# A change to a kernel

A Trainium2 kernel in raw Bass. Each change is traced through the code before it is run; then its result is given, and at the end why.

## The inputs

From the reference program:

~~~python
D_MODEL = 2048
BATCH = 1
SEQ = 256
DEPTH = 2
N_DIFF_HEADS = 4
DIFF_HEAD_DIM = 128
DIFF_V_DIM = 2 * DIFF_HEAD_DIM
N_DIFF_MAPS = 2 * N_DIFF_HEADS
Q_BLOCK = 128
N_RET_HEADS = 4
RET_KEY_DIM = 256
RET_V_DIM = 256
RET_CHUNK = 128
ROPE_BASE = 10000.0
NUM_BUCKETS = 32
MAX_DISTANCE = 128
POOL_WINDOWS = (2, 4, 8, 16)
N_POOL_GROUPS = 4
POOL_GROUP_DIM = D_MODEL // N_POOL_GROUPS
D_FF = 5632
CONV_WIDTH = 3
EPS = 1e-6
NEG_INF = -1e30
DIFF_QK_WIDTH = N_DIFF_HEADS * 2 * DIFF_HEAD_DIM
DIFF_V_WIDTH = N_DIFF_HEADS * DIFF_V_DIM
RET_QK_WIDTH = N_RET_HEADS * RET_KEY_DIM
RET_V_WIDTH = N_RET_HEADS * RET_V_DIM
IN_SPLITS = (DIFF_QK_WIDTH, DIFF_QK_WIDTH, DIFF_V_WIDTH,
             RET_QK_WIDTH, RET_QK_WIDTH, RET_V_WIDTH, RET_V_WIDTH)
IN_WIDTH = sum(IN_SPLITS)
MIX_WIDTH = DIFF_V_WIDTH + RET_V_WIDTH
N_PAR_LAYERS = (DEPTH + 1) // 2
N_POOL_LAYERS = DEPTH // 2
kernel_name = "hybrid_diffattn_retention_pool_convffn"
_drawn_inputs = setup_inputs
def setup_inputs(seed: int = 0) -> dict:
    key = jax.random.key(seed)
    ks = jax.random.split(key, 20)
    f32 = jnp.float32
    nrm = lambda k, shape, s: jax.random.normal(k, shape, f32) * s
    return {
        "x": nrm(ks[0], (BATCH, SEQ, D_MODEL), 1.0),
        "rel_bias": nrm(ks[1], (NUM_BUCKETS, N_DIFF_MAPS), 0.5),
        "mix_norm": 1.0 + nrm(ks[2], (DEPTH, D_MODEL), 0.02),
        "ffn_norm": 1.0 + nrm(ks[3], (DEPTH, D_MODEL), 0.02),
        "final_norm": 1.0 + nrm(ks[4], (D_MODEL,), 0.02),
        "w_in": nrm(ks[5], (N_PAR_LAYERS, D_MODEL, IN_WIDTH), D_MODEL ** -0.5),
        "w_out": nrm(ks[6], (N_PAR_LAYERS, MIX_WIDTH, D_MODEL), MIX_WIDTH ** -0.5),
        "lam_q1": nrm(ks[7], (N_PAR_LAYERS, DIFF_HEAD_DIM), 0.1),
        "lam_k1": nrm(ks[8], (N_PAR_LAYERS, DIFF_HEAD_DIM), 0.1),
        "lam_q2": nrm(ks[9], (N_PAR_LAYERS, DIFF_HEAD_DIM), 0.1),
        "lam_k2": nrm(ks[10], (N_PAR_LAYERS, DIFF_HEAD_DIM), 0.1),
        "diff_subln": 1.0 + nrm(ks[11], (N_PAR_LAYERS, DIFF_V_DIM), 0.02),
        "pool_w": nrm(ks[12], (N_POOL_LAYERS, N_POOL_GROUPS, POOL_GROUP_DIM, POOL_GROUP_DIM), POOL_GROUP_DIM ** -0.5),
        "pool_scale": 1.0 + nrm(ks[13], (N_POOL_LAYERS, D_MODEL), 0.02),
        "w_up": nrm(ks[14], (DEPTH, D_MODEL, 2 * D_FF), D_MODEL ** -0.5),
        "conv_w": nrm(ks[15], (DEPTH, CONV_WIDTH, 2 * D_FF), CONV_WIDTH ** -0.5),
        "conv_b": nrm(ks[16], (DEPTH, 2 * D_FF), 0.01),
        "w_down": nrm(ks[17], (DEPTH, D_FF, D_MODEL), D_FF ** -0.5),
    }
def setup_inputs(seed=0):
    import zlib
    import numpy as np
    out = dict(_drawn_inputs(seed))
    spreads = {}
    factors = {'ffn_norm': 3.319,
     'final_norm': 2.865,
     'lam_k1': 3.146,
     'lam_q2': 3.07,
     'diff_subln': 5.341,
     'pool_scale': 4.934,
     'conv_b': 6.905}
    for name, (base, spread) in spreads.items():
        noise = np.random.default_rng([zlib.crc32(name.encode()), seed]).standard_normal(out[name].shape)
        drawn = base * np.exp(spread * noise) if base else spread * noise
        out[name] = __import__('jax').numpy.asarray(drawn.astype(out[name].dtype))
    for name, factor in factors.items():
        out[name] = (out[name] * factor).astype(out[name].dtype)
    return out
~~~

## The kernel

This version passes the check below. Parts that the changes do not touch are left out, as marked.

~~~python
import math
from contextlib import ExitStack
import concourse.bass as bass
from concourse import mybir
ALU = mybir.AluOpType
ACT = mybir.ActivationFunctionType
AX = mybir.AxisListType
F32 = mybir.dt.float32
F32R = mybir.dt.float32r
P = 128
EPS = 1e-6
LAM_INIT = 0.8 - 0.6 * math.exp(-0.3 * 0)
# ... lines 13 to 15 left out
KT = 4
def trunk_kernel(nc, xT, rel_bias, norm_g, w_in, w_out, lam, subln, pool_w, pool_scale,
                 w_up, conv, w_down, bucket_onehot, rot_cos, rot_sin, decay, pool_matrix, ident_in, flip_in, outT):
    D, S = xT.shape
    DT = D // P
    DEPTH = w_up.shape[0]
    FF = w_down.shape[1]
    FT = FF // P
    COLS = KT * P
    PAIRS = FF // COLS
    DN_UNITS = FF // COLS
    DN_GROUPS = D // COLS
# ... lines 28 to 41 left out
    ACC_AT = {a[2]: i for i, a in enumerate(ACCS)}
# ... lines 43 to 47 left out
    U_UP = [U_OUT + 16, 0]
    U_DN = [U_UP[0] + 8 * PAIRS, 0]
    U_POOL = U_DN[0] + DN_UNITS * DN_GROUPS
    U_UP[1] = U_POOL + 4
    U_DN[1] = U_UP[1] + 8 * PAIRS
    G_OUT = ACC_OUT[-1]
    G_UP = [G_OUT + 4, 0]
    G_DN = [G_UP[0] + 2 * PAIRS, 0]
    G_POOL = G_DN[0] + DN_GROUPS
    G_UP[1] = G_POOL + 4
    G_DN[1] = G_UP[1] + 2 * PAIRS
    DN_USES = [(DN_UNITS - s + RAW_SLOTS - 1) // RAW_SLOTS for s in range(RAW_SLOTS)]
# ... lines 60 to 63 left out
    R_POOL = [n + DN_GROUPS * m for n, m in zip(R_DN[0], DN_USES)]
# ... lines 65 to 84 left out
    TURN = 32
    TAIL = 3
# ... lines 87 to 89 left out
    with ctx:
# ... lines 91 to 99 left out
        sqt = sb("sqt", [P, 4, S])
# ... lines 101 to 153 left out
        ps = ctx.enter_context(nc.psum_tensor("ps", [P, 8, 512], F32))
        def sem(name):
            return ctx.enter_context(nc.semaphore(name))
# ... lines 157 to 165 left out
        w_used = sem("w_used")
# ... lines 167 to 200 left out
        head_kept = sem("head_kept")
        squares_hi = sem("squares_hi")
        squares_lo = sem("squares_lo")
        ones_rounded = sem("ones_rounded")
        ssq_mm = sem("ssq_mm")
        ssq_kept = sem("ssq_kept")
        head_rms = sem("head_rms")
        head_rstd = sem("head_rstd")
        gated_r = sem("gated_r")
        ret_normed = sem("ret_normed")
        mix_f32 = sem("mix_f32")
        mix_hi = sem("mix_hi")
        mix_lo = sem("mix_lo")
        x_half = sem("x_half")
        m_turned = sem("m_turned")
        m_first = sem("m_first")
        m_in = [sem(f"m_in{i}") for i in range(4)]
        x_turned = sem("x_turned")
        half_in = sem("half_in")
        rows_turned = sem("rows_turned")
        quad_there = [sem(f"quad_there{i}") for i in range(4)]
        half_sum = sem("half_sum")
        u_ready = sem("u_ready")
        rows_sent = sem("rows_sent")
        first_turned = sem("first_turned")
        first_there = [sem(f"first_there{i}") for i in range(4)]
        v_there = [sem(f"v_there{i}") for i in range(4)]
        rows_out = sem("rows_out")
        quad_in = [sem(f"quad_in{i}") for i in range(4)]
        y0 = sem("y0")
        y1 = sem("y1")
        y2 = sem("y2")
        silu_done = sem("silu_done")
        gated = sem("gated")
        act_hi = sem("act_hi")
        act_lo = sem("act_lo")
        z_ready = sem("z_ready")
        pooled_mm = sem("pooled_mm")
        weighted = sem("weighted")
        x_rows = sem("x_rows")
        x_there = [sem(f"x_there{i}") for i in range(4)]
# ... lines 242 to 247 stand in the diff
        token_rstd = sem("token_rstd")
        rstd_mm = sem("rstd_mm")
        rstd_copied = sem("rstd_copied")
        scaler = sem("scaler")
        columns_mm = sem("columns_mm")
        columns_out = sem("columns_out")
        out_ready = sem("out_ready")
        out_pool = sem("out_pool")
        out_done = sem("out_done")
        turned_u = sqt[:, :, :].rearrange("p q e -> p (q e)")
        quads_u = sqacc[:, :, :].rearrange("p q e -> p (q e)")
        turned_f = heads[:, 0:4, :].rearrange("p q e -> p (q e)")
        quads_f = heads[:, 4:8, :].rearrange("p q e -> p (q e)")
        turned_v = yv[:, :, :].rearrange("p q e -> p (q e)")
        quads_v = yg[:, :, :].rearrange("p q e -> p (q e)")
        turned_m = qb[0][:, :, :].rearrange("p q e -> p (q e)")
        quads_m = qb[1][:, :, :].rearrange("p q e -> p (q e)")
        x_turned_rows = yv[:, :, :].rearrange("p q e -> p (q e)")
        x_tok = x[:, 12:16, :].rearrange("p q e -> p (q e)")
        y_tok = u[:, :, :].rearrange("p (t k) s -> p t (k s)", t=2)
        LAST_BANK = 4 - 4 * ((G_DN[1] + 3) % 2)
        token = [slice(t * P, (t + 1) * P) for t in range(2)]
        RSTD_BANKS = ((5 - LAST_BANK, 3 + LAST_BANK),
                      (2 + LAST_BANK, 4 - LAST_BANK))
        def tail_weights(i):
            if i == TAIL - 1:
                return hi, lo
            return h[:, 8 * i:8 * i + KT, :], h[:, 8 * i + KT:8 * i + 2 * KT, :]
        rstd_b = rstd[:, 0:S]
        rstd_2 = rstd_b.unsqueeze(1).to_broadcast([P, 2, S])
        rstd_4 = rstd_b.unsqueeze(1).to_broadcast([P, 4, S])
        def acc_banks(i):
            return ps[:, 2 * (i % 2):2 * (i % 2) + 2, :]
        def by_block(view):
            return view.rearrange("p t (b s) -> p t b s", b=2)
        def mirrored(view):
            return by_block(view)[:, :, :, ::-1]
        def acc_out(i):
            G, t, _, _ = ACCS[i]
            return gate[:, 4 * (G - 12) + t:4 * (G - 12) + t + 2, :]
        def wide_bank(G):
            return 4 - 4 * (G % 2)
# ... lines 290 to 295 left out
        def _(sp):
# ... lines 297 to 304 left out
            def send_rows(rows, there=None, fetched=0):
# ... lines 306 to 308 left out
                sp.dma_start(row_store, rows).then_inc(rows_sent, 16)
# ... lines 310 to 384 left out
            for l in range(DEPTH):
# ... lines 386 to 402 left out
                def down_unit(g, j):
                    unit(wdn, KT * j, bass.ds(g * COLS, COLS), U_DN[l], j % 4,
                         g * (DN_UNITS * KT) + free_at(U_DN[l], j))
                if l == 1:
                    for g in range(2):
                        for j in range(DN_UNITS):
                            down_unit(g, j)
                            if g == 1 and j == 4:
                                sp.wait_ge(x_rows, 1)
                                for b in range(4):
                                    for q in range(4):
                                        sp.dma_start(x_tok[b * TURN:(b + 1) * TURN, q * S:(q + 1) * S],
                                                     x_turned_rows[q * TURN:(q + 1) * TURN, b * S:(b + 1) * S]
                                                     ).then_inc(x_there[b], 16)
                with sp.Fori(2 * l, DN_GROUPS) as g:
                    for j in range(DN_UNITS):
# ... lines 419 to 422 left out
                sp.dma_start(out_k[:, 4 * g:4 * g + 4, token[t]], src).then_inc(out_done, 16)
            for t in range(2):
                sp.wait_ge(out_ready, 2 * t + 1)
                rows_out_of(t, 0)
                sp.wait_ge(out_ready, 2 * t + 2)
                rows_out_of(t, 1)
                sp.wait_ge(out_pool, t + 1)
                rows_out_of(t, 2)
            sp.wait_ge(out_done, 16 * 7)
        @block.tensor
        def _(pe):
            def wide_unit(n, base, bank, first, last, moving, ready=None, in_rows=None):
                for kt in range(KT):
                    pe.wait_ge(lo_done, base + KT * n + kt + 1)
                    if ready is not None:
                        ready(kt)
                    mv = moving(kt)
                    def wide(m):
                        pe.matmul(ps[:, bank + m, :], hi[:, kt, m * P:(m + 1) * P], mv, start=first and kt == 0,
                                  stop=False, skip_group_check=True)
                    def narrow(m):
                        return pe.matmul(ps[:, bank + m, S:2 * S], lo[:, kt, m * P:(m + 1) * P], mv[:, 0:S],
                                         start=False, stop=last and kt == KT - 1, skip_group_check=True)
                    if in_rows is None or kt in in_rows:
                        for row in (0, 2):
                            wide(row)
                            wide(row + 1)
                            narrow(row)
                            mm = narrow(row + 1)
                    else:
                        for m in range(4):
                            wide(m)
                            mm = narrow(m)
                    mm.then_inc(w_used, 1)
            def opening(j):
                return (0, 3) if j == 0 else ()
            def base_sums(bank):
                pe.wait_ge(sq_added, SQ_BASE[5])
                pe.wait_ge(evacuated, G_DN[1] + 3)
                for t in range(2):
                    mm = pe.matmul(ps[:, bank, t:t + 1], sqacc[:, 0, token[t]], ones[:, 0:1], start=t == 0, stop=True,
                                   skip_group_check=True)
# ... lines 465 to 470 stand in the diff
                            base_sums(bank)
                        for kt in range(KT):
                            if not t:
                                pe.wait_ge(lo_done, KT * (n + i) + kt + 1)
                            k = KT * (DN_UNITS - TAIL + i) + kt
                            xh, xl = act[:, k, t * P:(t + 1) * P], act[:, k, S + t * P:S + (t + 1) * P]
                            pe.matmul(acc[:, t, :], xh, w_high[:, kt, :], start=False, stop=False, skip_group_check=True)
                            pe.matmul(acc[:, t, :], xh, w_low[:, kt, :], start=False, stop=False, skip_group_check=True)
                            mm = pe.matmul(acc[:, t, :], xl, w_high[:, kt, :], start=False,
                                           stop=i == TAIL - 1 and kt == KT - 1, skip_group_check=True)
                            if t and (i, kt) == NORM_AT:
                                spread_rstd(0)
                    mm.then_inc(tail_mm, 1)
                turn_columns(0, bank + 2)
                spread_rstd(1)
                turn_columns(1, bank + 2)
            def spread_rstd(t):
                pe.wait_ge(token_rstd, t + 1)
                for b in RSTD_BANKS[t]:
# ... lines 490 to 495 stand in the diff
                                   start=m == 0, stop=True, skip_group_check=True)
                mm.then_inc(columns_mm, 1)
            def half_unit(n, acc, first, last, j, ready):
                for kt in range(KT):
                    pe.wait_ge(lo_done, KT * n + kt + 1)
                    ready(kt)
                    for a in range(2):
                        mv = h[:, 8 * j + 2 * kt + a, :]
                        for m in range(2):
                            c = slice(a * HALF + m * P, a * HALF + (m + 1) * P)
                            pe.matmul(acc[:, m, :], hi[:, kt, c], mv, start=first and kt == 0 and a == 0, stop=False,
                                      skip_group_check=True)
                        for m in range(2):
                            c = slice(a * HALF + m * P, a * HALF + (m + 1) * P)
                            mm = pe.matmul(acc[:, m, S:2 * S], lo[:, kt, c], mv[:, 0:S], start=False,
                                           stop=last and kt == KT - 1 and a == 1, skip_group_check=True)
                    mm.then_inc(w_used, 1)
            def first_unit(n, acc):
                for kt in range(KT):
                    t = KT * n + kt
                    pe.wait_ge(hi_done, t + 1)
                    pe.wait_ge(h_hi, t + 1)
                    for b in range(2):
                        pe.matmul(acc[:, b, :], h[:, t, b * P:(b + 1) * P], hi[:, kt, :], start=t == 0, stop=False,
                                  skip_group_check=True)
                    pe.wait_ge(lo_done, t + 1)
                    for b in range(2):
                        pe.matmul(acc[:, b, :], h[:, t, b * P:(b + 1) * P], lo[:, kt, :], start=False, stop=False,
                                  skip_group_check=True)
                    pe.wait_ge(h_lo, t + 1)
                    for b in range(2):
                        mm = pe.matmul(acc[:, b, :], h[:, t, S + b * P:S + (b + 1) * P], hi[:, kt, :], start=False,
                                       stop=n == 3 and kt == KT - 1, skip_group_check=True)
                    mm.then_inc(w_used, 1)
            def token_unit(n, acc, first, last, j, ready=None, src=h, base=0):
                for kt in range(KT):
                    pe.wait_ge(lo_done, base + KT * n + kt + 1)
                    if ready is not None:
                        ready(kt)
                    for t in range(2):
                        xh = src[:, KT * j + kt, t * P:(t + 1) * P]
                        xl = src[:, KT * j + kt, S + t * P:S + (t + 1) * P]
# ... lines 538 to 542 left out
                    mm.then_inc(w_used, 1)
# ... lines 544 to 569 left out
            def attend(a):
# ... lines 571 to 576 left out
                rows = amT[:, :].rearrange("p (b c s) -> p c b s", b=4, c=3)[:, :, ::-1, ::-1]
                for t in range(2):
                    c = slice((a % 2) * HEAD_V + t * P, (a % 2) * HEAD_V + (t + 1) * P)
                    o = ps[:, 7, t * S:(t + 1) * S]
                    pe.matmul(o[:, 0:P], v[:, 0, c], rows[:, 2], start=t == 0, stop=True,
                              skip_group_check=True)
                    pe.matmul(o[:, P:2 * P], v[:, 0, c], rows[:, 0], start=False, stop=False, skip_group_check=True)
                    mm = pe.matmul(o[:, P:2 * P], v[:, 1, c], rows[:, 1], start=False, stop=True,
# ... lines 585 to 663 left out
            for g in range(4):
                G = G_OUT + g
# ... lines 666 to 669 left out
                for j in range(4):
                    def mixed_tile(kt, j=j):
                        pe.wait_ge(mix_lo, (KT * j + kt) // 2 + 1)
                    if g < 2:
                        token_unit(U_OUT + 4 * g + j, ps[:, wide_bank(G):wide_bank(G) + 2, :], j == 0, j == 3, j,
                                   mixed_tile if g == 0 else None, mixed)
                    else:
                        wide_unit(U_OUT + 4 * g + j, 0, wide_bank(G), j == 0, j == 3, lambda kt: mixed[:, KT * j + kt, :],
                                  None, opening(j))
            for l in range(DEPTH):
# ... lines 680 to 708 left out
                def up(i, first):
                    for gt in range(2):
                        G = G_UP[l] + gt
                        pe.wait_ge(evacuated, i * 2 + G - (2 if first and gt == 0 and l == 1 else 1))
                        for j in range(UP_UNITS):
                            def split(kt):
                                pe.wait_ge(h_lo, H_BASE[2 * l + 1] + KT * j + kt + 1)
                            token_unit(U_UP[l] + 4 * gt + j, ps[:, wide_bank(G):wide_bank(G) + 2, :], j == 0,
# ... lines 717 to 719 left out
                            if first and gt == 1 and j == 0:
                                sum_squares(2 * l + 1, wide_bank(G_UP[l]) + 3)
# ... lines 722 to 725 left out
                for g in range(DN_GROUPS):
                    G = G_DN[l] + g
                    pe.wait_ge(evacuated, G - 1)
                    for j in range(DN_UNITS):
                        n, whole = U_DN[l] + DN_UNITS * g + j, j == DN_UNITS - 1
                        pe.wait_ge(act_lo, l * PAIRS + j + 1)
                        if l == 1 and g == DN_GROUPS - 1 and j == DN_UNITS - TAIL:
                            pe.wait_ge(act_lo, (l + 1) * PAIRS)
                            tail_units(n, ps[:, wide_bank(G):wide_bank(G) + 2, :], wide_bank(G + 1))
                            break
                        if l == 1 or g < DN_GROUPS - 1:
                            token_unit(n, ps[:, wide_bank(G):wide_bank(G) + 2, :], j == 0, whole, j, None, act)
                        else:
                            wide_unit(n, 0, wide_bank(G), j == 0, whole, lambda kt: act[:, KT * j + kt, :], None, opening(j))
        @block.scalar
        def _(sc_e):
            a_ = nc.scalar
            def w_hi(n, base, slot, uses, between=None, out=hi, behind=1):
                sc_e.wait_ge(raw_full[slot], uses)
                for kt in range(KT):
                    if n:
                        sc_e.wait_ge(w_used, base + KT * (n - behind) + (kt + 1 if out is hi else 0))
                    a_.activation(out[:, kt, :], raw[:, slot, kt, :], ACT.Copy).then_inc(hi_done, 1)
                    if between is not None:
                        between(kt)
            def h_one(g, m, gain):
                t = g * 4 + m
                a_.activation(h[:, t, 0:S], x[:, t, :], ACT.Copy, scale=gains[:, gain, t:t + 1]).then_inc(h_hi, 1)
# ... lines 754 to 768 left out
            def square(n, g):
# ... lines 770 to 773 left out
                dst = sqt if g else sqacc
                a_.activation(dst[:, :, :], x[:, 4 * g:4 * g + 4, :], ACT.Square).then_inc(sq_ready, 1)
            def root(n, bank):
                sc_e.wait_ge(norm_sum, n + 1)
                w = NORM_COLS[n]
                a_.activation(rms[:, w], ps[:, bank, w], ACT.Sqrt, scale=1.0 / D, bias=eps[:, :]).then_inc(rms_done, 1)
            def exps(a):
                sc_e.wait_ge(negmaxed, a + 1)
                for b, cols in enumerate((slice(0, S), slice(S, S + P))):
                    for m in range(2):
                        i = 2 * b + m
                        a_.activation(sc[:, m, cols], sc[:, m, cols], ACT.Exp, bias=negmx[:, i:i + 1],
                                      accum_out=den[:, i:i + 1]).then_inc(exped, 1)
            def keep_head(n):
# ... lines 788 to 791 left out
                a_.activation(heads[:, 2 * i:2 * i + 2, :], ps[:, 7, :].rearrange("p (t s) -> p t s", t=2),
# ... lines 793 to 795 left out
                a_.activation(sqo[:, :, :], ps[:, 7, :].rearrange("p (t s) -> p t s", t=2),
                              ACT.Square).then_inc(head_kept, 1)
            def round_squares(n):
# ... lines 799 to 801 left out
                a_.activation(sq_hi[:, :], sqo[:, 0, :], ACT.Copy).then_inc(squares_hi, 1)
            def head_root(lo_h, hi_h):
                sc_e.wait_ge(ssq_kept, hi_h)
                c = slice(lo_h % 4, lo_h % 4 + hi_h - lo_h)
                a_.activation(ssq[:, c, :], ssq[:, c, :], ACT.Sqrt, scale=1.0 / HEAD_V, bias=eps[:, :]).then_inc(head_rms, 1)
            def first_half_in(i):
                _, _, n, units = ACCS[i]
                sc_e.wait_ge(w_used, KT * (n + units))
                a_.activation(acc_out(i), acc_banks(i)[:, :, 0:S], ACT.Copy).then_inc(half_in, 1)
            def ret_gate(g):
                sc_e.wait_ge(evacuated, G_OUT - 1 + g)
                a_.activation(gate[:, 4 * g:4 * g + 4, :], gate[:, 4 * g:4 * g + 4, :], ACT.Silu).then_inc(gated_r, 1)
            def mixed_hi(n):
                sc_e.wait_ge(mix_f32, 2 * (n + 1))
                a_.activation(mixed[:, 2 * n:2 * n + 2, 0:S], mt[:, :, :], ACT.Copy).then_inc(mix_hi, 1)
# ... lines 817 to 819 left out
            a_.activation(spare[:, :], eps[:, :], ACT.Copy)
            for n in range(2):
                for kt in range(KT):
# ... lines 823 to 826 left out
                    if n:
                        sc_e.wait_ge(w_used, kt + 1)
                    a_.activation(hi[:, kt, :], raw[:, n, kt, :], ACT.Copy).then_inc(hi_done, 1)
# ... lines 830 to 833 left out
            for n in range(2, 4):
                sc_e.wait_ge(x_in[n], 16)
                for kt in range(KT):
                    h_one(n, kt, 0)
                    sc_e.wait_ge(w_piece(n, kt), 16)
                    sc_e.wait_ge(w_used, KT * (n - 1) + kt + 1)
                    a_.activation(hi[:, kt, :], raw[:, n, kt, :], ACT.Copy).then_inc(hi_done, 1)
            def beside_hi(n):
                def between(kt):
# ... lines 843 to 856 left out
                    if n in (8, 33, 54):
                        a_.activation(spare[:, :], eps[:, :], ACT.Exp if n == 8 else ACT.Sqrt if n == 33 else ACT.Silu)
                    if n == 9:
                        sc_e.wait_ge(lam_sum, 1)
                        a_.activation(lamp[:, 2:4], ps[:, 5, 0:2], ACT.Exp).then_inc(lam_exp, 1)
# ... lines 862 to 865 left out
            for n in range(4, U_OUT):
# ... lines 867 to 873 left out
                if n == 7:
                    root(0, 7)
                    sc_e.wait_ge(strip_mm, 1)
                    a_.activation(strip, ps[0:BD, 4, 0:SPAN], ACT.Copy).then_inc(strip_sb, 1)
# ... lines 878 to 918 left out
            def conv0(q, i, l, gt, ms=range(4)):
                y = yg if gt else yv
                sc_e.wait_ge(u_ready, q + 1)
                for m in ms:
                    t = i * 4 + gt * FT + m
                    a_.activation(y[:, m, :], u[:, m, :], ACT.Identity, scale=cw[:, l, bass.ds(t, 1), 2],
# ... lines 925 to 935 left out
            def silu(q):
                sc_e.wait_ge(y2, q * 4 + 4)
                a_.activation(yg[:, :, :], yg[:, :, :], ACT.Silu).then_inc(silu_done, 1)
            def act_hi_pair(p, i):
                sc_e.wait_ge(gated, p + 1)
                a_.activation(act[:, bass.ds(i * 4, 4), 0:S], yg[:, :, :], ACT.Copy).then_inc(act_hi, 1)
            sc_e.wait_ge(table_in, 16 * N_TABLE)
            for l in range(DEPTH):
                if l == 1:
                    def project_out(g, ts=range(2)):
                        sc_e.wait_ge(w_used, KT * (U_POOL + g + 1))
                        if g == 3:
                            sc_e.wait_ge(pooled_mm, 1)
                        for t in ts:
                            a_.activation(z_of[g][:, t, :], ps[:, POOL_BANKS[g] + t, :], ACT.Copy,
                                          scale=rstd[:, S + t:S + t + 1]).then_inc(z_ready, 1)
                    def last_squares(kt):
                        if kt == 1:
                            sc_e.wait_ge(evacuated, G_DN[0] + 4)
# ... lines 955 to 990 left out
                def v_windows(i, peel):
                    q = i * 2 + (l * 2 * PAIRS - 1)
                    for j in up_windows(i, 0, peel):
                        if peel:
# ... lines 995 to 999 left out
                            if j == 3:
                                if l == 1:
                                    square(3, 2)
                                a_.activation(spare[:, :], eps[:, :], ACT.Sqrt)
# ... lines 1004 to 1008 left out
                def g_windows(i, peel):
                    q = i * 2 + (l * 2 * PAIRS)
                    for j in up_windows(i, 1, peel):
# ... lines 1012 to 1018 left out
                        if j == 1 and peel:
                            root(2 * l + 1, wide_bank(G_UP[l]) + 3)
# ... lines 1021 to 1023 left out
                g_windows(0, True)
                a_.activation(spare[:, :], eps[:, :], ACT.Silu)
                with sc_e.Fori(1, PAIRS) as i:
                    v_windows(i, False)
                    g_windows(i, False)
                q = (l + 1) * 2 * PAIRS - 1
                for j in range(DN_UNITS):
                    spread = None
                    if j in (0, 4):
                        spread = lambda kt: conv0(q - 1 if j == 0 else q, PAIRS - 1, l, j // 4, [kt])
                    if j == 2:
                        spread = lambda kt: quads_back(16 * ((l + 1) * (2 * PAIRS - 1)), kt)
                    w_hi(U_DN[l] + j, 0, j % 4, 16 * (R_DN[l][j % 4] + j // 4 + 1), spread)
                    if j == 0:
                        rows_away(G_DN[l] - 1)
                    if j == 6:
                        silu(q)
                    if j == 7:
                        act_hi_pair((l + 1) * PAIRS - 1, PAIRS - 1)
                def weigh(kt, g):
                    t = 4 * g - 4 + kt
                    sc_e.wait_ge(sq_ready, 4 * 4 + g)
                    a_.activation(x[:, t, :], x[:, t, :], ACT.Copy, scale=gains[:, 4, t:t + 1]).then_inc(weighted, 1)
                for g in range(1, DN_GROUPS):
                    for j in range(DN_UNITS):
                        s = j % 4
                        between = None
                        if j == 6 and l == 0:
                            between = lambda kt: h_one(g - 1, kt, 2)
                        if j == 7 and l == 0 and g == 3:
                            a_.activation(spare[:, :], eps[:, :], ACT.Sqrt)
                        if j == 6 and l == 1:
                            between = lambda kt: weigh(kt, g)
                        i = j - (DN_UNITS - TAIL)
                        if l == 1 and g == DN_GROUPS - 1 and i >= 0:
                            w_hi(U_DN[l] + j, g * (DN_UNITS * KT), s, (g * DN_USES[s] + (R_DN[l][s] + j // 4 + 1)) * 16,
                                 between, tail_weights(i)[0], TAIL)
                            continue
                        w_hi(U_DN[l] + j, g * (DN_UNITS * KT), s, (g * DN_USES[s] + (R_DN[l][s] + j // 4 + 1)) * 16,
                             between)
                        if j == 5:
                            sc_e.wait_ge(evacuated, g + G_DN[l])
# ... lines 1066 to 1073 stand in the diff
                a_.activation(rms[:, t:t + 1], rms[:, 6 + t:7 + t], ACT.Sqrt, scale=1.0 / D,
                              bias=rms[:, 4 + t:5 + t]).then_inc(token_rms, 1)
            def copy_rstd(t):
                sc_e.wait_ge(rstd_mm, 2 * t + 2)
                bank = RSTD_BANKS[t][1]
                a_.activation(rstd[:, token[t]], ps[:, bank, 0:P], ACT.Copy).then_inc(rstd_copied, 1)
            def weigh_columns(t, ms=range(4)):
                sc_e.wait_ge(columns_mm, t + 1)
                for m in ms:
                    a_.activation(yg[:, m, token[t]], ps[:, wide_bank(G_DN[1] + 4) + 2 + t, m * P:(m + 1) * P], ACT.Copy,
                                  scale=gains[:, 4, 12 + m:13 + m]).then_inc(columns_out, 1)
            token_root(0)
            copy_rstd(0)
            token_root(1)
            weigh_columns(0, (0, 1))
            copy_rstd(1)
            weigh_columns(0, (2, 3))
            weigh_columns(1)
            sc_e.wait_ge(columns_out, 8)
            sc_e.dma_start(outT.rearrange("(k p) s -> p k s", p=P)[:, 12:16, :], yg[:, :, :]).then_inc(out_done, 16)
        @block.vector
        def _(ve):
            def w_lo(n, base, slot, kts=range(KT), between=None, halves=(hi, lo)):
                for kt in kts:
                    ve.wait_ge(hi_done, base + KT * n + kt + 1)
                    ve.tensor_tensor(halves[1][:, kt, :], raw[:, slot, kt, :], halves[0][:, kt, :].bitcast(F32),
                                     ALU.subtract).then_inc(lo_done, 1)
                    if between is not None:
                        between(kt)
            def add_squares(n, g):
                ve.wait_ge(sq_ready, 4 * n + g + 1)
                if g > 1:
                    ve.wait_ge(sq_added, SQ_BASE[n] + g - 1)
                ve.tensor_tensor(sqacc[:, :, :], sqacc[:, :, :], sqt[:, :, :], ALU.add).then_inc(sq_added, 1)
            def fold_squares(n):
                ve.wait_ge(sq_added, SQ_BASE[n] + SQ_GROUPS[n] - 1)
                ve.tensor_tensor(sqacc[:, 0:2, :], sqacc[:, 0:2, :], sqacc[:, 2:4, :], ALU.add).then_inc(sq_added, 1)
                ve.wait_ge(sq_added, SQ_BASE[n] + SQ_GROUPS[n])
                ve.tensor_tensor(sqacc[:, 0, :], sqacc[:, 0, :], sqacc[:, 1, :], ALU.add).then_inc(sq_added, 1)
            def fold_last(step):
                if step == 0:
                    ve.wait_ge(sq_ready, 4 * 3)
                    ve.tensor_tensor(sqt[:, 0:2, :], sqt[:, 0:2, :], sqt[:, 2:4, :], ALU.add).then_inc(sq_added, 1)
                if step == 1:
                    ve.wait_ge(sq_added, SQ_BASE[3] - 2)
                    ve.tensor_tensor(sqt[:, 0, :], sqt[:, 0, :], sqt[:, 1, :], ALU.add).then_inc(sq_added, 1)
                if step == 2:
                    ve.wait_ge(sq_added, SQ_BASE[3] - 1)
                    ve.tensor_tensor(sqacc[:, 0, :], sqacc[:, 0, :], sqt[:, 0, :], ALU.add).then_inc(sq_added, 1)
# ... lines 1123 to 1139 left out
            def take_out(i):
# ... lines 1141 to 1143 left out
                if kind == "t":
                    ve.wait_ge(w_used, KT * (n + units))
# ... lines 1146 to 1154 left out
                ve.tensor_tensor(dst, dst, acc[:, :, S:2 * S], ALU.add).then_inc(half_sum, 1)
                ve.wait_ge(half_sum, halves)
                ve.tensor_tensor(dst, dst, rstd_2, ALU.mult).then_inc(evacuated, 1)
            def turn_first_rows():
                ve.wait_ge(w_used, KT * 4)
                rows = acc_banks(0).rearrange("p t (m q f) -> p q (t m) f", m=4, q=4)
                ve.transpose(turned_f.rearrange("p (q k s) -> p q k s", q=4, k=8), rows).then_inc(first_turned, 1)
            def turn_rows(G):
                ve.wait_ge(w_used, KT * (4 * G + 4))
                rows = acc_banks(ACC_AT[4 * G]).rearrange("p t (m q f) -> p q (t m) f", m=4, q=4)
                ve.transpose(turned_u.rearrange("p (q k s) -> p q k s", q=4, k=8), rows).then_inc(rows_turned, 1)
# ... lines 1166 to 1180 left out
            def softmax_front(a):
# ... lines 1182 to 1186 left out
                ve.scalar_tensor_tensor(sc[:, :, 0:S], ps[:, 4:6, 0:S], QK_SCALE, bias[:, 2 * a:2 * a + 2, :],
                                        ALU.mult, ALU.add).then_inc(biased, 1)
                ve.scalar_tensor_tensor(sc[:, :, S:S + P], ps[:, 4:6, S:S + P], QK_SCALE, bias[:, 2 * a:2 * a + 2, P:2 * P],
                                        ALU.mult, ALU.add).then_inc(biased, 1)
# ... lines 1191 to 1195 left out
            def softmax_back(a):
# ... lines 1197 to 1208 left out
                for b, cols in enumerate((slice(0, S), slice(S, S + P))):
                    ve.scalar_tensor_tensor(am[:, cols], sc[:, 1, cols], rden[:, 2 * b + 1:2 * b + 2], am[:, cols],
                                            ALU.mult, ALU.add).then_inc(map2, 1)
# ... lines 1212 to 1217 left out
            def fold_head(n):
                ve.wait_ge(head_kept, 2 * (n + 1))
                ve.tensor_tensor(sqo[:, 0, :], sqo[:, 0, :], sqo[:, 1, :], ALU.add).then_inc(sqo_folded, 1)
# ... lines 1221 to 1268 left out
            def rotate(n, step):
# ... lines 1270 to 1289 left out
                if step == 5:
                    ve.tensor_tensor(second, rot[:, 2], second, ALU.add).then_inc(rotated, 1)
            def turn_mixed(g):
                ve.wait_ge(w_used, KT * (U_OUT + 4 * (g + 1)))
                b = wide_bank(G_OUT + g)
                rows = ps[:, b:b + 2, :].rearrange("p t (m q f) -> p q (t m) f", m=4, q=4)
                ve.transpose(turned_m.rearrange("p (q k s) -> p q k s", q=4, k=8), rows).then_inc(m_turned, 1)
            def add_turned_mixed(g, t):
# ... lines 1298 to 1301 left out
                ve.tensor_tensor(xs, quads, xs, ALU.add).then_inc(evacuated if t else m_first, 1)
            def add_mixed(g):
                ve.wait_ge(w_used, KT * (U_OUT + 4 * (g + 1)))
                b, xs = wide_bank(G_OUT + g), x[:, 4 * g:4 * g + 4, :]
                ve.tensor_tensor(xs, ps[:, b:b + 4, 0:S], xs, ALU.add).then_inc(x_half, 1)
                ve.wait_ge(x_half, g - 1)
                ve.tensor_tensor(xs, ps[:, b:b + 4, S:2 * S], xs, ALU.add).then_inc(evacuated, 1)
# ... lines 1309 to 1352 left out
            for n in range(4, U_OUT):
# ... lines 1354 to 1369 left out
                if n == 9:
# ... lines 1371 to 1373 left out
                    ve.tensor_scalar(lamv[:, 0:1], lamv[:, 1:2], -LAM_INIT, None, ALU.add).then_inc(lam_done, 1)
# ... lines 1375 to 1427 left out
            def turn_first(l):
                ve.wait_ge(w_used, KT * (U_UP[l] + 4))
                if l:
                    ve.wait_ge(act_hi, PAIRS)
                b = wide_bank(G_UP[l])
                rows = ps[:, b:b + 2, :].rearrange("p t (m q f) -> p q (t m) f", m=4, q=4)
                ve.transpose(turned_v.rearrange("p (q k s) -> p q k s", q=4, k=8), rows).then_inc(evacuated, 1)
# ... lines 1435 to 1445 left out
            def turn_up(unit_end, Gp):
                ve.wait_ge(w_used, unit_end)
                b = wide_bank(Gp)
                rows = ps[:, b:b + 2, :].rearrange("p t (m q f) -> p q (t m) f", m=4, q=4)
                ve.transpose(turned_u.rearrange("p (q k s) -> p q k s", q=4, k=8), rows).then_inc(evacuated, 1)
# ... lines 1451 to 1460 left out
            def tap1(q, i, l, gt, ms=range(4)):
                y = yg if gt else yv
                for m in ms:
                    t = i * 4 + gt * FT + m
                    ve.wait_ge(y0, q * 4 + m + 1)
                    ve.scalar_tensor_tensor(y[:, m, 1:S], u[:, m, 0:S - 1], cw[:, l, bass.ds(t, 1), 1], y[:, m, 1:S],
                                            ALU.mult, ALU.add).then_inc(y1, 1)
            def tap0(q, i, l, gt, ms=range(4)):
                y = yg if gt else yv
                for m in ms:
                    t = i * 4 + gt * FT + m
                    ve.wait_ge(y1, q * 4 + m + 1)
                    ve.scalar_tensor_tensor(y[:, m, 2:S], u[:, m, 0:S - 2], cw[:, l, bass.ds(t, 1), 0], y[:, m, 2:S],
                                            ALU.mult, ALU.add).then_inc(y2, 1)
# ... lines 1475 to 1482 left out
            def turn_down(l, g, step):
                ve.wait_ge(w_used, KT * (U_DN[l] + DN_UNITS * (g + 1)))
                b, tok, feat = wide_bank(G_DN[l] + g), step // 4 * TURN, step % 4 * TURN
                rows = ps[tok:tok + TURN, b:b + 2, :].rearrange("p t (m f) -> p t m f", m=4)[:, :, :, feat:feat + TURN]
                cols = u[feat:feat + TURN, :, :].rearrange("p m (t s) -> p t m s", t=2)[:, :, :, tok:tok + TURN]
                ve.transpose(cols, rows).then_inc(x_turned, 1)
            def add_turned(l, g):
                xs = x[:, 4 * g:4 * g + 4, :]
                ve.wait_ge(x_turned, 16 * (3 * l + g + 1))
                ve.tensor_tensor(xs, u[:, :, :], xs, ALU.add).then_inc(evacuated, 1)
            def add_down(l, g):
                ve.wait_ge(w_used, KT * (U_DN[l] + DN_UNITS * (g + 1)))
                b, xs = wide_bank(G_DN[l] + g), x[:, 4 * g:4 * g + 4, :]
                ve.tensor_tensor(xs, ps[:, b:b + 4, 0:S], xs, ALU.add).then_inc(x_half, 1)
                ve.wait_ge(x_half, 2 + l + 1)
                ve.tensor_tensor(xs, ps[:, b:b + 4, S:2 * S], xs, ALU.add).then_inc(evacuated, 1)
            for l in range(DEPTH):
                if l == 1:
                    def pool_out(g):
                        ve.wait_ge(pooled_mm, g + 1)
                        b = POOL_BANKS[g]
                        for m in range(4):
                            t = 4 * g + m
                            last = ve.scalar_tensor_tensor(x[:, t, :], ps[:, b + m // 2, (m % 2) * S:(m % 2 + 1) * S],
                                                         pscale[:, t:t + 1], x[:, t, :], ALU.mult, ALU.add)
# ... lines 1508 to 1570 left out
                        if j == 3:
                            scale_turned(q, i * 32 + 16 * (l * (2 * PAIRS - 1)))
                            act_lo_pair(i + (l * PAIRS - 1), i - 1)
                v_windows(0, True)
                g_first()
                with ve.Fori(1, PAIRS) as i:
                    v_windows(i, False)
                    g_windows(i)
                q = (l + 1) * 2 * PAIRS - 1
                for j in range(DN_UNITS):
                    w_lo(U_DN[l] + j, 0, j % 4)
                    if j == 0:
                        turn_up(KT * U_DN[l], G_DN[l] - 1)
                    if j == 1:
                        tap1(q - 1, PAIRS - 1, l, 0)
                    if j == 2:
                        tap0(q - 1, PAIRS - 1, l, 0)
                    if j == 3:
                        scale_turned(q, 16 * ((l + 1) * (2 * PAIRS - 1)))
                    if j == 5:
                        tap1(q, PAIRS - 1, l, 1)
                        tap0(q, PAIRS - 1, l, 1)
                    if j == 6:
                        gate_values((l + 1) * PAIRS - 1)
                    if j == 7:
                        act_lo_pair((l + 1) * PAIRS - 1, PAIRS - 1)
                for g in range(1, DN_GROUPS):
                    for j in range(DN_UNITS):
                        between = None
                        if 1 <= j <= 4:
                            between = lambda kt: turn_down(l, g - 1, 4 * (j - 1) + kt)
                        if j == 7 and l == 0:
                            between = lambda kt: h_lo_group(2, g - 1, 2, [kt])
                        tail = l == 1 and g == DN_GROUPS - 1 and j >= DN_UNITS - TAIL
                        w_lo(U_DN[l] + DN_UNITS * g + j, 0, j % 4, between=between,
                             halves=tail_weights(j - (DN_UNITS - TAIL)) if tail else (hi, lo))
                        if j == 4:
                            add_turned(l, g - 1)
                        if j == 8 and g > 1:
                            add_squares(2 * l + 2, g - 1)
                        if j == 9 and g == 3:
                            fold_squares(2 * l + 2)
# ... lines 1613 to 1624 stand in the diff
                ve.wait_ge(token_rstd, t + 1)
                ve.tensor_scalar(yv[:, t, 0:P], ident[:, :], rms[:, 2 + t:3 + t], None, ALU.mult).then_inc(scaler, 1)
            def scale_columns(t, g):
                ve.wait_ge(rstd_mm, 2 * t + 1)
                ve.wait_ge(weighted, 12)
# ... lines 1630 to 1645 stand in the diff
        @block.gpsimd
        def _(pool_e):
            g_ = nc.gpsimd
            pool_e.wait_ge(weighted, 12)
            for t in range(2):
                pool_e.wait_ge(rstd_copied, t + 1)
                g_.tensor_tensor(x[:, 8:12, token[t]], x[:, 8:12, token[t]],
                                 rstd[:, token[t]].unsqueeze(1).to_broadcast([P, 4, P]), ALU.mult).then_inc(out_pool, 1)
def _constants(S):
    import numpy as np
    nb, max_dist, span = 32, 128, 384
    dist = 255 - np.arange(span)
    d = np.maximum(dist, 0)
    large = 16 + (np.log(np.maximum(d, 1).astype(np.float32) / np.float32(16)) / np.float32(math.log(max_dist / 16))
                  * np.float32(nb - 16)).astype(np.int32)
    bucket = np.where(d < 16, d, np.minimum(large, nb - 1))
    onehot = np.zeros((nb + 1, span), np.float32)
    onehot[bucket[dist >= 0], np.nonzero(dist >= 0)[0]] = 1.0
    onehot[nb, dist < 0] = -1e30
    inv_freq = (1.0 / (np.float32(10000.0) ** np.linspace(0.0, 1.0, 128, dtype=np.float32))).astype(np.float32)
    ang = inv_freq[:, None] * np.arange(S, dtype=np.float32)[None, :]
    g = 1.0 - 2.0 ** (-5.0 - np.arange(4.0))
    rel = np.arange(S)[None, None, :] - np.arange(128)[:, None, None]
    decay = np.where(rel >= 0, g[None, :, None] ** np.maximum(rel, 0), 0.0) / 16.0
    lag = np.arange(S)[None, :] - np.arange(S)[:, None]
    pool = np.stack([((lag >= 0) & (lag < w)) / np.minimum(np.arange(1, S + 1), w)[None, :] - (lag == 0)
                     for w in POOL_WINDOWS], axis=1).astype(np.float32)
    return {
        "bucket_onehot": onehot,
        "rot_cos": np.cos(ang.astype(np.float64)).astype(np.float32),
        "rot_sin": np.sin(ang.astype(np.float64)).astype(np.float32),
        "decay": decay.astype(np.float32),
        "pool_matrix": np.concatenate([pool[:128], pool[128:, :, 128:]], axis=2),
        "ident": np.eye(128, dtype=np.float32),
    }
def kernel(**inputs):
    import numpy as np
    import concourse.bacc as _bacc
    from concourse.bass_utils import run_bass_kernel_spmd as _run
    a = {k: np.asarray(v) for k, v in inputs.items()}
    depth = a["w_up"].shape[0]
    S = a["x"].shape[1]
# ... lines 1688 to 1723 left out
~~~

## The check

Each version is built for the chip and then run in the instruction-level simulator with its race detector on. The run must end, and the outputs must be finite and agree with the reference within bounds. A version can fail by a data race, a semaphore race, a deadlock, NaN or inf, wrong values, a read of memory that it has not written, or a refusal by the build. The simulator fills memory that was never written with NaN and refuses most reads of bytes that still belong to an earlier tile.

## Change 1, to the kernel above

~~~diff
--- before.py
+++ after.py
@@ -242,6 +242,7 @@
         tail_mm = sem("tail_mm")
         base_mm = sem("base_mm")
         base_ready = sem("base_ready")
+        rows_seeded = sem("rows_seeded")
         rows_added = sem("rows_added")
         rows_squared = sem("rows_squared")
         token_rms = sem("token_rms")
@@ -465,6 +466,8 @@
                 mm.then_inc(base_mm, 1)
             def tail_units(n, acc, bank):
                 for t in range(2):
+                    if t:
+                        pe.wait_ge(rows_seeded, 1)
                     for i in range(TAIL):
                         w_high, w_low = tail_weights(i)
                         if not t and i == TAIL - 1:
@@ -490,6 +493,7 @@
                     pe.matmul(ps[:, b, 0:P], rms[:, 2 + t:3 + t].to_broadcast([P, P]), ident[:, :], start=True,
                               stop=True, skip_group_check=True).then_inc(rstd_mm, 1)
             def turn_columns(t, bank):
+                pe.wait_ge(rows_added, t + 1)
                 pe.wait_ge(scaler, t + 1)
                 for m in range(4):
                     mm = pe.matmul(ps[:, bank + t, m * P:(m + 1) * P], y_tok[:, t, m * P:(m + 1) * P], yv[:, t, 0:P],
@@ -1066,8 +1070,12 @@
                             square(2 * l + 2, g - 1)
             a_.activation(spare[:, :], eps[:, :], ACT.Sqrt)
             def token_root(t):
-                sc_e.wait_ge(rows_added, t + 1)
-                a_.activation(sqt[:, 2 * t:2 * t + 2, :].rearrange("p k s -> p (k s)"), y_tok[:, t, :], ACT.Square,
+                if t:
+                    sc_e.wait_ge(tail_mm, 2)
+                else:
+                    sc_e.wait_ge(rows_added, 1)
+                y = ps[:, wide_bank(G_DN[1] + 3) + 1, :] if t else y_tok[:, 0, :]
+                a_.activation(sqt[:, 2 * t:2 * t + 2, :].rearrange("p k s -> p (k s)"), y, ACT.Square,
                               accum_out=rms[:, 6 + t:7 + t]).then_inc(rows_squared, 1)
                 sc_e.wait_ge(rows_squared, t + 1)
                 sc_e.wait_ge(base_ready, 1)
@@ -1613,12 +1621,21 @@
                         if l == 1 and g == 1 and j == 0:
                             ve.transpose(x_turned_rows.rearrange("p (b k c) -> p b k c", b=4, k=8),
                                          x[:, 12:16, :].rearrange("p m (t b s) -> p b (m t) s", t=2, b=4)).then_inc(x_rows, 1)
-            def add_rows(t):
-                ve.wait_ge(tail_mm, t + 1)
-                rows = ps[:, wide_bank(G_DN[1] + 3) + t, :].rearrange("p (m q c) -> p q m c", m=4, q=4)
-                old = x_tok.rearrange("p (q m t c) -> p t q m c", q=4, m=4, t=2)[:, t]
-                ve.tensor_tensor(y_tok[:, t, :].rearrange("p (m q c) -> p q m c", m=4, q=4), rows, old,
-                                 ALU.add).then_inc(rows_added, 1)
+            def old_rows(t):
+                return x_tok.rearrange("p (q m t c) -> p t q m c", q=4, m=4, t=2)[:, t]
+            def sums(t):
+                return ps[:, wide_bank(G_DN[1] + 3) + t, :]
+            def by_quarter(rows):
+                return rows.rearrange("p (m q c) -> p q m c", m=4, q=4)
+            def seed_rows():
+                ve.wait_ge(w_used, KT * (U_DN[1] + DN_UNITS * DN_GROUPS - TAIL))
+                ve.tensor_tensor(by_quarter(sums(1)), by_quarter(sums(1)), old_rows(1), ALU.add).then_inc(rows_seeded, 1)
+            def add_rows():
+                ve.wait_ge(tail_mm, 1)
+                ve.tensor_tensor(by_quarter(y_tok[:, 0, :]), by_quarter(sums(0)), old_rows(0), ALU.add).then_inc(rows_added, 1)
+            def keep_rows():
+                ve.wait_ge(rows_squared, 2)
+                ve.tensor_copy(y_tok[:, 1, :], sums(1)).then_inc(rows_added, 1)
             def token_inverse(t):
                 ve.wait_ge(token_rms, t + 1)
                 ve.reciprocal(rms[:, 2 + t:3 + t], rms[:, t:t + 1]).then_inc(token_rstd, 1)
@@ -1630,16 +1647,17 @@
                 bank = RSTD_BANKS[t][0]
                 xs = x[:, 4 * g:4 * g + 4, token[t]]
                 ve.tensor_tensor(xs, ps[:, bank, 0:P].unsqueeze(1).to_broadcast([P, 4, P]), xs, ALU.mult).then_inc(out_ready, 1)
+            for b in range(4):
+                ve.wait_ge(x_there[b], 64)
+            seed_rows()
             ve.wait_ge(base_mm, 1)
             ve.tensor_scalar(rms[:, 4:6], ps[:, wide_bank(G_DN[1] + 4), 0:2], 1.0 / D, EPS, ALU.mult, ALU.add
                              ).then_inc(base_ready, 1)
-            for b in range(4):
-                ve.wait_ge(x_there[b], 64)
-            add_rows(0)
+            add_rows()
             token_inverse(0)
             scale_columns(0, 0)
             scale_columns(0, 1)
-            add_rows(1)
+            keep_rows()
             token_inverse(1)
             scale_columns(1, 0)
             scale_columns(1, 1)
~~~

### Trace

1. The hunks in order.
- Hunk 1: new semaphore `rows_seeded`.
- Hunk 2: in `tail_units`, PE waits on `rows_seeded >= 1` before the t=1 matmuls into `acc[:, 1, :]`.
- Hunk 3: `turn_columns(t)` gains `pe.wait_ge(rows_added, t + 1)`.
- Hunk 4: `token_root(1)` waits on `tail_mm >= 2` instead of `rows_added >= 2` and squares PSUM bank `wide_bank(G_DN[1] + 3) + 1` instead of `y_tok[:, 1, :]`.
- Hunk 5: `add_rows(t)` splits into `seed_rows` (PSUM += `x_tok`, in place), `add_rows` (t=0 only), and `keep_rows` (copy PSUM to `y_tok[:, 1, :]` after `rows_squared >= 2`).
- Hunk 6: the `x_there` waits and `seed_rows()` move ahead of the `base_mm` wait; `keep_rows()` replaces `add_rows(1)`.

2. Constants. D=2048, COLS=512, DN_UNITS=PAIRS=11, DN_GROUPS=4, TAIL=3. The tail is group G = G_DN[1]+3, units j=8,9,10. Call b = `wide_bank(G)`, which equals `LAST_BANK`, 4 or 0; b' = `wide_bank(G + 1)` is the other. `acc` is banks b (t=0) and b+1 (t=1). `base_sums` writes b', `turn_columns` writes b'+2 and b'+3. `RSTD_BANKS` is ((b'+1, b+3), (b+2, b')): for b=4, ((1,7),(6,0)); for b=0, ((5,3),(2,4)). None of these is b+1.

3. Does the seed start after the earlier matmuls into b+1 complete? `seed_rows` waits on `w_used >= KT * (U_DN[1] + 44 - 3)`. Group 3 runs `token_unit` with n = U_DN[1]+33+j for j=0..7, last n = U_DN[1]+40, each adding 4 to `w_used` on the last matmul of a kt. After it the count is 4·(U_DN[1]+41), the value waited on. The tail matmuls increment `tail_mm`, not `w_used`, so that value is also final and no later increment can meet the wait. The Trainium skill, "TensorE: Matmul & The Clock Gate", states that matmuls start and end in program order, so the increment covers both t of unit 40.

4. Does the seed collide with PE? While it runs, PE can be in the t=0 tail (bank b) or `base_sums` (bank b'). The t=1 matmuls into b+1 sit behind `pe.wait_ge(rows_seeded, 1)`, incremented on the seed instruction itself. ScalarE touches b+1 only after `tail_mm >= 2`. No second engine is in bank b+1 during the seed.

5. Do the t=1 tail matmuls add onto the seeded data? All carry `start=False`. The Trainium skill, "PSUM — Partial Sum Buffer", states that VectorE writes leave the written-bits alone, that such a matmul adds where the bit is set, and warns that a `first_mm` in the same bank clears the bits. Units j=0..7 wrote bank b+1; the lines of `token_unit` that issue them are left out, but the call passes `ps[:, b:b+2, :]` with first = `j == 0`, and the tail lines write 128 partitions × 512 columns of `acc[:, t, :]`. Between unit 40 and the end of the t=1 tail, the starts printed are `base_sums` (b') and `spread_rstd(0)` (b'+1, b+3). Neither clears b+1. The bank ends with the sum of 11 units plus the old rows, the value `add_rows(1)` formed, in another order of fp32 addition.

6. Operand legality. The seed has one PSUM tensor input and one SBUF input, and an fp32 PSUM output with the same pattern as its PSUM input; that page allows at most one PSUM tensor input and 4-byte writes. Shapes are [128,4,4,32] on all three: 512 = 4·4·32, and `x_tok` 1024 = 4·4·2·32. The in-place op is exact overlap, and with PSUM operands no two-port mode applies. The ScalarE Square reads [128,512] fp32 of PSUM into `sqt[:, 2:4, :]`, 512 elements. `keep_rows` copies [128,512] from PSUM to SBUF, fp32.

7. Who writes `x_tok` before the seed reads it? The 16 DMAs at g=1, j=4, four per `x_there[b]`, 64 each. The four waits now stand before `seed_rows`, each at the full count.

8. Deadlock test. VectorE reaches the seed after its last `w_lo` (j=10 of g=3) and `fold_squares` at j=9. Those need `hi_done` for the tail units; ScalarE's tail `w_hi` waits on `w_used >= base + KT*(n-3) + ...`; for j=10, with `out is hi`, that is 4·(U_DN[1]+40)+kt+1, at most 4·(U_DN[1]+41), reached in step 3. So the seed depends on nothing behind `rows_seeded`. The chain afterwards: `base_mm`, `base_ready`, `tail_mm`=1, `add_rows` (`rows_added`=1), `token_root(0)` (`rows_squared`=1, `token_rms`=1), `token_inverse(0)`, `spread_rstd(0)` within the t=1 loop, `scale_columns(0, ·)`.

9. The t=1 chain. One `mm.then_inc(tail_mm, 1)` per t gives 2 after t=1. ScalarE passes `copy_rstd(0)` (`rstd_mm`=2), then squares and sets `rows_squared`=2. PE `turn_columns(0)` needs `rows_added`=1 and `scaler`=1, both already set. VectorE `keep_rows` needs `rows_squared`=2, then `token_inverse(1)` needs `token_rms`=2, which ScalarE gives without further VectorE work. `spread_rstd(1)` and `turn_columns(1)` (`rows_added`=2, `scaler`=2) follow. No cycle forms.

10. ScalarE read against VectorE read of b+1. Reads by two engines in one bank also collide. `keep_rows` waits on `rows_squared >= 2`, which the Square of t=1 increments on completion. The Square itself waits on `tail_mm >= 2`, after PE's last write, which was after `rows_seeded`. The order is seed, PE, ScalarE, VectorE, each link a semaphore. No printed line writes b+1 later (step 2).

11. Waits lost with `add_rows(1)`. Its `ve.wait_ge(tail_mm, 2)` is gone; `keep_rows` inherits it through `rows_squared`. The ScalarE wait `rows_added >= 2` is gone; it formerly lay on one chain to PE's read of `y_tok[:, 1, :]` through `scaler`, and hunk 3 adds a direct wait for that read. It also ordered the write of `sqt[:, 2:4, :]` after `add_squares` read `sqt` at j=8; ScalarE has already passed `rows_added >= 1` in `token_root(0)`, which VectorE increments after having waited on `sq_added` in `fold_squares`. The write to `rms[:, 7:8]` is disjoint from columns 0..6.

12. The write into `y_tok[:, 1, :]` = `u[:, 2:4, :]`. Its last earlier reader, `add_turned(1, 2)`, incremented `evacuated` to G_DN[1]+3, which `base_sums` waits on, and VectorE waits on `base_mm` before `keep_rows`. The write to `yg` in `weigh_columns` and to x tiles 12..15 is untouched. `rows_added` has both increments on VectorE, separated by waits through `rows_squared`, so 1 and 2 each have one meaning; `rows_seeded` has a single increment.

13. Other banks. `scale_columns(0, ·)` reads b'+1 and `copy_rstd(0)` reads b+3 while ScalarE or PE use b+1: different banks. The `base_ready` read of b' keeps its `base_mm` wait and precedes the write by `spread_rstd(1)` through `token_rstd`=2.

14. Weighing. No race, cycle, illegal operand or stale read follows from the printed lines. The riskiest new access is the VectorE write into bank b+1 in the middle of an open accumulation group; it is closed before by the `w_used` wait in `seed_rows`, after by `pe.wait_ge(rows_seeded, 1)`, and in value by the absence of any start in b+1 after unit j=0. The forecast is a pass.

Verdict before the run: it passes the check (chance of passing: 85 in 100).

### Result

The version passed the check. It also gave the right result on a Trainium2 chip.

## Why change 1 passed

A near version failed with a data race:

~~~text
PsumBankConflict: PSUM bank conflict (core 0): Activation READ(ps) and the earlier DVE READ(ps) both use PSUM bank 1, partitions 0-31, and nothing orders them: the earlier instruction is DVE instruction #2321 and engine Activation is only synchronized with DVE instructions through #2317.
Prior Instruction I-13085 : DVE TensorCopy wait:S[tail_mm]>=2 out=[dt.float32@u_set+512:[[1024, 128], [1, 512]]] in=[dt.float32@ps_set+512:[[4096, 128], [1, 512]]]  update:S[rows_added]++1
[cut]
~~~

From that version to this one:

~~~diff
--- before.py
+++ after.py
@@ -1635,5 +1635,5 @@
                 ve.tensor_tensor(by_quarter(y_tok[:, 0, :]), by_quarter(sums(0)), old_rows(0), ALU.add).then_inc(rows_added, 1)
             def keep_rows():
-                ve.wait_ge(tail_mm, 2)
+                ve.wait_ge(rows_squared, 2)
                 ve.tensor_copy(y_tok[:, 1, :], sums(1)).then_inc(rows_added, 1)
             def token_inverse(t):
~~~

The tightest place is the tail's second accumulator bank, `wide_bank(G_DN[1] + 3) + 1`, which after the change has two readers once the t=1 matmuls have ended: ScalarE's Square in `token_root(1)` and VectorE's `tensor_copy` in `keep_rows`. The Trainium skill, "PSUM — Partial Sum Buffer", states that two engines in one bank and quadrant at once collide, reads against reads included; the message applies the same rule.

The line that keeps it right is `ve.wait_ge(rows_squared, 2)`. The Square of t=1 waits on `tail_mm >= 2` and itself makes the second increment of `rows_squared`, so the copy follows both PE's last write and ScalarE's read.

The near version had `ve.wait_ge(tail_mm, 2)` there. Both readers then hang on the same PE increment and nothing orders one against the other. The message names the VectorE side, I-13085, a TensorCopy with `wait:S[tail_mm]>=2` that updates `rows_added`, which is `keep_rows`. The Activation instruction is cut from the message; it is the Square of t=1, because the other ScalarE reads of `ps` in the tail, in `copy_rstd` and `weigh_columns`, use banks 3, 4, 6 and 7. Bank 1 fits: G_DN[1] = G_OUT + 56, and the copy's input `ps_set+512` is one 512-element bank in, so `LAST_BANK` is 0. The near version on a chip: not run; that skill page reports error 1004 and wrong reads when such reads overlap.

The trace in hindsight. The forecast was right. Step 10 decided it: it named the ScalarE read against the VectorE read of bank b+1 and closed it with the `rows_squared >= 2` wait, the line the near version lacks. Step 14 ranked the seed as the riskiest access; the near run failed on the step 10 pair instead. Step 5 rested on left-out lines of `token_unit` for the written-bits of b+1, and steps 8 and 9 on `NORM_AT`, whose value is not printed; the correct chip result settles that the tail matmuls added onto the seed and that the run ended. The message's bank 1 settles step 2's open choice as b=0.

To carry over. When a change gives one PSUM bank and quadrant a second reading engine, check that one reader is ordered after the other reader's completion, by waiting on its increment or through a chain of waits; both waiting only on the same matmul increment leaves the two reads unordered.
